# A change to a kernel

A Trainium2 kernel in raw Bass. Each change is traced through the code before it is run; then its result is given, and at the end why.

## The inputs

From the reference program:

~~~python
D_MODEL = 1024
BATCH = 1
SEQ = 512
DEPTH = 2
A_HEAD_DIM = 64
A_Q_HEADS = 8
A_KV_HEADS = 2
WINDOW = 128
ROPE_THETA = 10000.0
B_HEADS = 4
B_HEAD_DIM = 128
B_CONV = 4
B_CHUNK = 64
LRU_WIDTH = D_MODEL
LRU_BLOCKS = 4
LRU_CONV = 4
LRU_C = 8.0
D_FF = 4 * D_MODEL
A_Q_W = A_Q_HEADS * A_HEAD_DIM
A_KV_W = A_KV_HEADS * A_HEAD_DIM
B_W = B_HEADS * B_HEAD_DIM
HYB_SPLITS = (A_Q_W, A_KV_W, A_KV_W, 3 * B_W, B_W, B_HEADS, B_HEADS)
HYB_PROJ = A_Q_W + 2 * A_KV_W + 4 * B_W + 2 * B_HEADS
MIX_W = A_Q_W + B_W
N_HYB = (DEPTH + 1) // 2
N_REC = DEPTH // 2
DN_ALPHA = (2 * DEPTH) ** 0.25
DN_BETA = (8 * DEPTH) ** -0.25
LN_EPS = 1e-5
NORM_EPS = 1e-6
HEAD_DIM = 64
A_GROUPS = ((128, 1), (512, 4), (2048, 16))
A_HEADS_PER_GROUP = 4
A_HEADS = A_HEADS_PER_GROUP * len(A_GROUPS)
A_WIDTH = A_HEADS * HEAD_DIM
B_HEADS_2 = D_MODEL // HEAD_DIM
B_WIDTH = B_HEADS_2 * HEAD_DIM
N_A = DEPTH // 2
N_B = DEPTH - N_A
D_FF_2 = 2816
CONV_W = 3
ROPE_DIM = HEAD_DIM // 4
BLK = 128
def setup_inputs(seed=0):
    out = dict(first_inputs(seed))
    for name, value in second_inputs(seed + 1).items():
        if name != "x":
            out[name + "_2"] = value
    return out
def setup_inputs(seed=0):
    import zlib
    import numpy as np
    out = dict(_drawn_inputs(seed))
    spreads = {}
    factors = {'hyb_sinks': 26.336,
     'hyb_a_log': 3.104,
     'hyb_norm_w': 23.337,
     'rec_b_a': 51.386,
     'rec_b_x': 8.0,
     'conv_b_2': 4.932}
    for name, (base, spread) in spreads.items():
        noise = np.random.default_rng([zlib.crc32(name.encode()), seed]).standard_normal(out[name].shape)
        drawn = base * np.exp(spread * noise) if base else spread * noise
        out[name] = __import__('jax').numpy.asarray(drawn.astype(out[name].dtype))
    for name, factor in factors.items():
        out[name] = (out[name] * factor).astype(out[name].dtype)
    return out
~~~

## The kernel

This version passes the check below. Parts that the changes do not touch are left out, as marked.

~~~python
import numpy as np
import concourse.bass as bass
from concourse import mybir
from contextlib import ExitStack
F = mybir.dt.float32
R = mybir.dt.float32r
ACT = mybir.ActivationFunctionType
ALU = mybir.AluOpType
AXX = mybir.AxisListType.X
T = 512
ALPHA = 4 ** 0.25
STOP = None
VEC_SIZES = [
    ("ln1g", 16), ("ln1b", 16), ("ln2g", 16), ("ln2b", 16), ("ng", 64), ("kvn", 8),
    ("hcw", 48), ("hnw", 1), ("sink", 8), ("alog", 1), ("dtb", 1),
    ("rcw", 32), ("rcb", 8), ("rba", 8), ("rbx", 8), ("lam", 8),
    ("bf", 1), ("fcw", 264), ("fcb", 88),
]
VEC_AT = {}
_n = 0
for _name, _k in VEC_SIZES:
    VEC_AT[_name] = _n
    _n += _k
NVEC = _n
# ... lines 25 to 31 stand in the diff
        out[name] = (at, k)
        at += k
    return out, at
def plan_units():
    plan = [("hyb", i, 8) for i in range(23)] + [("hwo", i, 8) for i in range(8)]
    def mlp(l):
        out = []
        for q in range(4):
            out += [(f"w1_{l}", q * 8 + m, 8) for m in range(8)]
            out += [(f"w2_{l}", q * 8 + m, 8) for m in range(8)]
        return out
    def ffn(l):
        out = []
        for q, n in enumerate((8, 8, 6)):
            out += [(f"up_{l}", 2 * (q * 8 + i) + s, 8) for i in range(n) for s in range(2)]
# ... lines 47 to 53 stand in the diff
    plan += ffn(0)
    plan += [("kvf", i, 8) for i in range(17)] + [("wqb", i, 8) for i in range(8)]
    plan += [("wob", i, 8) for i in range(8)]
    plan += ffn(1)
    return plan
class Program:
    def __init__(self, sems, dsems):
        self.sems = sems
        self.dsems = dsems
        self.q = {e: [] for e in ("pe", "act", "dve", "pool", "sp")}
# ... lines 64 to 67 left out
    def waits(self, e, after):
        out = []
        for t in flat(after):
            if self.seen[e].get(t[0], 0) < t[1]:
                self.seen[e][t[0]] = t[1]
                out.append(t)
        return out
    def op(self, e, fn, *after, inc=True):
        w = self.waits(e, after)
        if inc:
            self.count[e] += 1
        self.q[e].append((w, fn, (e, 1) if inc else None))
        return (e, self.count[e]) if inc else None
    def dma(self, e, out, in_, *after):
        ring = self.dsems[e]
        s = ring[self.ndma[e] % len(ring)]
        self.ndma[e] += 1
        before = self.dlast.get(s)
        w = self.waits(e, [after, before or []])
        self.dlast[s] = (s, (before[1] if before else 0) + 16)
        self.q[e].append((w, lambda g: g.dma_start(out, in_), (s, 16)))
        return self.dlast[s]
    def now(self, *engines):
        return [(e, self.count[e]) for e in engines if self.count[e]]
    def fence(self, *also, engines=("pe", "act", "dve", "pool")):
        j = self.now("pe", "act", "dve", "pool") + list(flat(also))
        for e in engines:
            w = self.waits(e, j)
            if w:
                self.q[e].append((w, None, None))
        return j
    def play(self, e, eng):
        for w, fn, inc in self.q[e]:
            for s, v in w:
                eng.wait_ge(self.sems[s], v)
# ... lines 103 to 105 left out
            if inc is not None:
                ins.then_inc(self.sems[inc[0]], inc[1])
def flat(x):
    if x is None:
        return
    if isinstance(x, tuple) and len(x) == 2 and isinstance(x[0], str):
        yield x
        return
    for y in x:
        yield from flat(y)
def build_program(nc, D):
# ... lines 117 to 125 stand in the diff
        WL = sb("WL", [128, NW, 1024], R)
        X = sb("X", [128, 8, T])
        XH = sb("XH", [128, 8, T], R)
        XL = sb("XL", [128, 8, T], R)
        Y = sb("Y", [128, 8, T])
        TM = sb("TM", [128, 8, T])
        VEC = sb("VEC", [128, NVEC])
        CST = sb("CST", [128, len(SMALL) * 128])
        COL = sb("COL", [128, 256])
        with nc.sbuf_tensor("H", [128, 32, T], R) as H:
            pass
        AR = sb("AR", [128, 32, T])
        PS = [ctx.enter_context(nc.psum_tensor(f"ps{i}", [128, T], F)) for i in range(8)]
        cst = {n: CST[:, 128 * i:128 * i + 128] for i, n in enumerate(SMALL)}
        ident, ones, onesd = cst["ident"], cst["ones"], cst["onesd"]
        def vec(name, i=0, n=1, lo=0, hi=128):
            a = VEC_AT[name] + i
            return VEC[lo:hi, a:a + n]
        def act(out, in_, func, *after, scale=1.0, bias=0.0, accum=None):
            def go(g):
                kw = {} if accum is None else {"accum_out": accum}
                return g.activation(out, in_, func, bias=bias, scale=scale, **kw)
            return p.op("act", go, *after)
        def tt(out, a, b, op, *after, e="dve"):
            return p.op(e, lambda g: g.tensor_tensor(out, a, b, op), *after)
        def ts(out, a, s1, op0, *after, s2=None, op1=ALU.bypass, e="dve"):
            return p.op(e, lambda g: g.tensor_scalar(out, a, s1, s2, op0, op1), *after)
        def stt(out, a, s, b, op0, op1, *after):
            return p.op("dve", lambda g: g.scalar_tensor_tensor(out, a, s, b, op0, op1), *after)
        def copy(out, a, *after, e="dve"):
            return p.op(e, lambda g: g.tensor_copy(out, a), *after)
        def mm(out, lhsT, rhs, start, stop, *after, inc=False):
            return p.op("pe", lambda g: g.matmul(out, lhsT, rhs, start=start, stop=stop), *after, inc=inc)
        def tr(out, in_, idn, *after, inc=False):
            return p.op("pe", lambda g: g.transpose(out, in_, idn), *after, inc=inc)
        def scan(out, a, b, *after):
            return p.op("dve", lambda g: g.tensor_tensor_scan(out, a, b, 0.0, ALU.mult, ALU.add), *after)
# ... lines 163 to 166 left out
        def fill(out, value, *after):
            return p.op("dve", lambda g: g.memset(out, value), *after)
        def f32(ap):
            return ap.bitcast(F)
        def split(h, l, src, *after):
            a = act(h, src, ACT.Copy, *after)
            return [a, tt(l, src, f32(h), ALU.subtract, a, *after)]
        PLAN = plan_units()
        groups, i = [], 0
        while i < len(PLAN):
            name, at, kb = PLAN[i]
# ... lines 178 to 181 left out
        for gi, (name, at, kb, u, n) in enumerate(groups):
# ... lines 183 to 185 left out
        wtok = {}
        wfree = {}
        nx = {"group": 0, "split": 0, "unit": 0}
        def load_group():
            gi = nx["group"]
            if gi >= len(groups):
                return
            nx["group"] += 1
            name, at, kb, u, n = groups[gi]
            free = gread.get(gi - NRAW)
            dst = RAW[:, gi % NRAW, 0:n, 0:kb * 128]
            src = D[name][at:at + n, :, :].rearrange("u p c -> p u c")
            gtok[gi] = p.dma("sp", dst, src, free)
        def split_unit(u):
            if u >= len(PLAN):
                return
            gi, k = where[u]
            kb = PLAN[u][2]
            s = u % NW
            src = RAW[:, gi % NRAW, k, 0:kb * 128]
            wtok[u] = split(WH[:, s, 0:kb * 128], WL[:, s, 0:kb * 128], src, gtok[gi], wfree.get(s))
# ... lines 207 to 214 stand in the diff
                nx["split"] += 1
        def next_unit(name):
            u = nx["unit"]
            assert PLAN[u][0] == name, (PLAN[u], name)
            nx["unit"] += 1
            split_to(u + NW)
            return u
        bank = {"n": 0}
        bfree = {}
        def next_bank(n=4):
            b = bank["n"] % n
            bank["n"] += 1
            return b
        together = []
        def first_units(name, n, xh, xl, xtok):
# ... lines 230 to 234 left out
            toks = {}
            for k in range(kb):
                for i in range(n):
# ... lines 238 to 241 left out
                    wh, wl = WH[:, s, 128 * k:128 * k + 128], WL[:, s, 128 * k:128 * k + 128]
# ... lines 243 to 248 left out
        def unit(name, xh, xl, xtok):
            if together:
                got = together.pop(0)
                assert got[0] == name
                return got[1:]
            u = next_unit(name)
            kb, s = PLAN[u][2], u % NW
            b = next_bank()
            out = PS[b][:, :]
            tok = None
            for k in range(kb):
                wh, wl = WH[:, s, 128 * k:128 * k + 128], WL[:, s, 128 * k:128 * k + 128]
                mm(out, wh, xh[k], k == 0, False, wtok[u] if k == 0 else None, bfree.get(b) if k == 0 else None, xtok[k])
                mm(out, wh, xl[k], False, False)
                tok = mm(out, wl, xh[k], False, k == kb - 1, inc=k == kb - 1)
            wfree[s] = tok
            return b, out, tok
        def unit_tok(name, n, xtok, strided):
# ... lines 267 to 275 left out
            for t in range(4):
# ... lines 277 to 279 left out
                for k in range(8):
                    tk = slice(t, T, 4) if strided else slice(128 * t, 128 * t + 128)
                    wh = WH[:, s:s + n, 128 * k:128 * k + 128]
                    wl = WL[:, s:s + n, 128 * k:128 * k + 128]
# ... lines 284 to 286 left out
                    tok = mm(out, XH[:, k, tk], wl, False, k == 7, inc=t == 3 and k == 7)
            for u in us:
                wfree[u % NW] = tok
            split_to(us[-1] + NW)
            return bs, tok
        def v_pair(dst, name, xtok, strided):
            bs, tok = unit_tok(name, 2, xtok, strided)
            for i, b in enumerate(bs):
                src = PS[b][:, :].rearrange("p (t n c) -> p t n c", t=2, n=2)
# ... lines 296 to 301 stand in the diff
            if m == 0:
                st["s2"] = act(S2, y, ACT.Square, tok, st.get("free"))
                st["s1"] = copy(S1, y, tok, st.get("free"), e="pool") if mean else None
                st["sq"] = {}
                return
            sq = TM[:, 6 + m % 2, :]
            a = act(sq, y, ACT.Square, tok, st["sq"].get(m % 2), st.get("sqfree") if m < 3 else None)
            st["s2"] = tt(S2, S2, sq, ALU.add, a, st["s2"])
            st["sq"][m % 2] = st["s2"]
            if mean:
                st["s1"] = tt(S1, S1, y, ALU.add, tok, st["s1"], e="pool")
        def rstd_of(out, var_psum, scale, eps, *after):
            a = act(out, var_psum, ACT.Ln, *after, bias=eps, scale=scale)
            return act(out, out, ACT.Exp, a, scale=-0.5)
        def stats_end(mean, eps_col):
            S1, S2, RS = TM[:, 0, :], TM[:, 1, :], TM[:, 2, :]
            b2 = next_bank()
            t2 = mm(PS[b2][:, :], onesd, S2, True, True, st["s2"], bfree.get(b2), inc=True)
            if not mean:
                r = rstd_of(RS, PS[b2][:, :], 1.0, eps_col, t2)
                bfree[b2] = r
                st["free"] = t2
                return None, [], r, None
            b1 = next_bank()
            t1 = mm(PS[b1][:, :], onesd, S1, True, True, st["s1"], bfree.get(b1), inc=True)
            a = act(S1, PS[b1][:, :], ACT.Square, t1)
            v = tt(S2, PS[b2][:, :], S1, ALU.subtract, a, t2)
            bfree[b2] = v
            v2 = ts(S2, S2, 0.0, ALU.max, v)
# ... lines 331 to 356 stand in the diff
            pe = p.now("pe")
# ... lines 358 to 370 stand in the diff
            RS = TM[:, 2, :]
            b = next_bank()
            A1, A2, A3, A4 = {}, {}, {}, {}
            for i in range(11):
                if i < 8:
                    t = TM[:, 3 + i % 3, :]
                    A1[i] = stt(t, Y[:, i, :], vec("ng", gi + i), RS, ALU.mult, ALU.mult, r, ytok[i], A2.get(i - 3))
                    A2[i] = xw[i] = tt(X[:, i, :], X[:, i, :], t, ALU.add, A1[i], xw[i], e="pool")
                m = i - 2
                if with_stats and 0 <= m < 8:
                    sq = TM[:, 6 + m % 2, :]
                    A3[m] = act(sq, X[:, m, :], ACT.Square, xw[m], A4.get(m - 2))
                    A4[m] = mm(PS[b][:, :], onesd, sq, m == 0, m == 7, A3[m], bfree.get(b), inc=True)
            if not with_stats:
                return None
# ... lines 386 to 408 stand in the diff
            return base[lo:hi, a:a + k]
        dbg_n = [0]
        def dump(what, *after):
            if "dbg" in D and dbg_n[0] < 16:
                j = p.fence()
                n = dbg_n[0]
                t = p.dma("pool", D["dbg"][n].rearrange("(k p) t -> p k t", p=128), what, j)
                dbg_n[0] += 1
                p.fence(t)
# ... lines 418 to 457 left out
        def attention(jobs, scale, lse=None):
            n = len(jobs)
            S = {}
# ... lines 461 to 517 left out
            def F_(i):
                nk = jobs[i]["nk"]
# ... lines 520 to 531 left out
            for i in range(n + 2):
                if i + 1 < n:
                    A(i + 1)
                if i < n:
                    B(i)
                    C(i)
                if 0 <= i - 1 < n:
                    Dn(i - 1)
                    E_(i - 1)
                    F_(i - 1)
# ... lines 542 to 547 stand in the diff
                xw[m] = stt(X[:, m, :], X[:, m, :], ALPHA, ps, ALU.mult, ALU.add, tok, xw[m])
                bfree[b] = xw[m]
                stat(X[:, m, :], m, xw[m], True)
        def mlp(l, xt):
            hfree = {}
            rfree = {}
            first_units(f"w1_{l}", 3, *XHL, xt)
            for q in range(4):
                ht = []
# ... lines 557 to 580 left out
        def ffn(l, xt):
# ... lines 582 to 585 left out
            for q, n in enumerate((8, 8, 6)):
                ht = []
                o = 16 * (q % 2)
                for m in range(n):
                    g, v = TM[:, 2 + 2 * (i % 2), :], TM[:, 3 + 2 * (i % 2), :]
                    c = []
                    for s, dst in ((0, g), (1, v)):
                        blk = 22 * s + q * 8 + m
                        b, ps, tok = unit(f"up_{l}", *XHL, xt)
                        w = lambda j, blk=blk: vec("fcw", 132 * l + 3 * blk + j)
                        a = conv_psum(dst, ps, w, 3, vec("fcb", 44 * l + blk), tok, rfree.get(i % 2))
                        bfree[b] = a
                        c.append(a)
                    hh, hl = H[:, o + m, :], H[:, o + 8 + m, :]
                    a = act(g, g, ACT.Gelu_apprx_tanh, c[0])
                    a = tt(g, g, v, ALU.mult, a, c[1], e="pool")
                    d = act(hh, g, ACT.Copy, a, hfree.get(q - 2))
                    e = tt(hl, g, f32(hh), ALU.subtract, d, hfree.get(q - 2))
                    rfree[i % 2] = e
# ... lines 605 to 610 stand in the diff
                        yt[m] = act(Y[:, m, :], ps, ACT.Copy, tok)
                    else:
                        yt[m] = tt(Y[:, m, :], Y[:, m, :], ps, ALU.add, tok, yt[m])
                    bfree[b] = yt[m]
                    if q == 2:
                        stat(Y[:, m, :], m, yt[m], False)
                hfree[q] = tok
            return yt
        def hybrid(xt):
            first_units("hyb", 3, *XHL, xt)
            sl = lambda i: AR[:, i, :]
            QKV = [sl(i) for i in range(12)]
            Z = [sl(12 + i) for i in range(4)]
            QA = [sl(16 + i) for i in range(4)]
            KA, VA = sl(20), sl(21)
# ... lines 626 to 634 stand in the diff
            ta = act(r[0], ps[32:36, :], ACT.Identity, tok, bias=vec("dtb", 0, 1, 32, 36))
            bfree[b] = [ta, tb]
            sp = softplus_rows(r[0], r[0], r[1:5], ta)
            ea = act(COL[32:36, 200:201], vec("alog", 0, 1, 32, 36), ACT.Exp)
            g = ts(r[0], r[0], COL[32:36, 200:201], ALU.mult, sp, ea, s2=-1.0, op1=ALU.mult)
            gt = []
            for c in range(4):
                gs = slice(128 * c, 128 * c + 128)
                gt.append(scan(GR[32:36, gs], ones[32:36, :], r[0][:, gs], g))
# ... lines 644 to 650 left out
            zt = []
# ... lines 652 to 656 left out
            for i in range(8):
                sq, rs = TM[:, 2 + i % 2, :], TM[:, 4 + i % 2, :]
                a = act(sq, QKV[i], ACT.Square, qkvt[i], free.get(("s", i % 2)))
                b = next_bank()
                t = mm(PS[b][:, :], ones, sq, True, True, a, bfree.get(b), inc=True)
                free[("s", i % 2)] = t
                rr = rstd_of(rs, PS[b][:, :], 1.0, EPS6, t, free.get(("r", i % 2)))
                bfree[b] = rr
                if i < 4:
                    qkvt[i] = stt(QKV[i], QKV[i], 128 ** -0.5, rs, ALU.mult, ALU.mult, rr)
                else:
# ... lines 668 to 673 stand in the diff
                               TM[:, 6 + i % 2, :], rt[i - 2] if i > 1 else None, b))
            bs, tok = unit_tok("hyb", 1, xt, False)
            bfree[bs[0]] = act(VA, PS[bs[0]][:, :], ACT.Copy, tok)
            p.fence()
            jobs = []
            otok = [None] * 8
            def out_of(j):
                def then(t):
                    otok[j] = split(XH[:, j, :], XL[:, j, :], PS[j][:, :], t)
                return then
            for j in range(4):
                for hp in range(2):
                    h = 4 * hp + j
                    lo = 64 * hp
                    for n in range(4):
                        k0 = max(n - 1, 0)
                        job = dict(q=QA[j][lo:lo + 64, 128 * n:128 * n + 128], k=KA[lo:lo + 64, 128 * k0:128 * n + 128],
                                   nk=128 * (n + 1 - k0), v=[VA[:, 128 * c + lo:128 * c + lo + 64] for c in range(k0, n + 1)],
                                   out=PS[j][lo:lo + 64, 128 * n:128 * n + 128], sink=vec("sink", h),
                                   mask=c0("slide")[:, 256 - 128 * (n + 1 - k0):256])
# ... lines 694 to 710 left out
            I = ident
            for pair in range(2):
# ... lines 713 to 807 left out
                S = {h: [W[h][4][:, 0:128], W[h][4][:, 128:256]] for h in hs}
                VN = {h: [W[h][4][:, 256:384], W[h][4][:, 384:512]] for h in hs}
                for c in range(4):
                    gs = slice(128 * c, 128 * c + 128)
                    for x, h in enumerate(hs):
# ... lines 813 to 817 left out
                        t1 = mm(PS[pb][:, 0:128], f_[:, gs], b_[:, gs], True, c == 0, k.get("vfree"), inc=c == 0)
                        if c:
                            t1 = mm(PS[pb][:, 0:128], c_[:, gs], so, False, True, k["S"], inc=True)
# ... lines 821 to 824 left out
                        t2 = mm(PS[pb + 2][:, gs], vn, d_[:, gs], c == 0, True, v, inc=True)
# ... lines 826 to 832 left out
                for x, h in enumerate(hs):
# ... lines 834 to 837 left out
                    a = act(a_, o, ACT.Square, k["o"])
                    t = mm(PS[pb + 3][:, :], ones, a_, True, True, a, inc=True)
                    r = rstd_of(b_, PS[pb + 3][:, :], 1.0 / 128, EPS6, t)
                    y = stt(c_, o, vec("hnw"), b_, ALU.mult, ALU.mult, r)
                    y = tt(c_, c_, Z[h], ALU.mult, y, e="pool")
                    otok[4 + h] = split(XH[:, 4 + h, :], XL[:, 4 + h, :], c_, y)
                p.fence()
            bfree.clear()
# ... lines 846 to 911 stand in the diff
        def dilated(xt):
            sl = lambda i: AR[:, i, :]
            QA, KA = [sl(i) for i in range(6)], [sl(6 + i) for i in range(6)]
            VA = [sl(12 + i) for i in range(6)]
            c2 = lambda name, lo=0, hi=128: c_of(ARf[:, 18 * T:], at2, name, lo, hi)
            j = p.fence()
            p.fence(p.dma("pool", ARf[:, 18 * T:18 * T + n2], D["c2"], j))
            rt = []
            first_units("qkv", 3, *XHL, xt)
# ... lines 921 to 991 left out
            otok = []
            p.fence()
            for jb in range(6):
                g = jb // 2
                s = c2("sel2", 0, 4)[:, 128 * (jb % 2):128 * (jb % 2) + 128]
                b = PS[jb % 2]
                t = mm(b[:, :], s, Lg[g], True, True, et[g], otok[jb - 2] if jb > 1 else None, inc=True)
                a = tt(OB[jb], OB[jb], b[:, :], ALU.mult, t)
                otok.append(split(XH[:, jb, :], XL[:, jb, :], OB[jb], a))
            p.fence()
            bfree.clear()
# ... lines 1003 to 1041 stand in the diff
                def then(t):
                    otok[jb] = split(XH[:, jb, :], XL[:, jb, :], PS[jb % 4][:, :], t)
                    for job in jobs:
                        if job["jb"] == jb + 4:
                            job["outfree"] = otok[jb]
                return then
            for jb in range(8):
                for hp in range(2):
                    h = 2 * jb + hp
                    lo = 64 * hp
# ... lines 1052 to 1060 stand in the diff
            attention(jobs, 1.0)
            p.fence()
# ... lines 1063 to 1068 stand in the diff
                b, ps, tok = unit(name, XHL[0][:nk], XHL[1][:nk], otok)
                yt.append(act(Y[:, m, :], ps, ACT.Copy, tok))
                bfree[b] = yt[-1]
                stat(Y[:, m, :], m, yt[m], False)
            return yt
        def tail(yt, gi, eps):
            _, _, r, _ = stats_end(False, eps)
            return rms_add(r, gi, yt)
        try:
# ... lines 1078 to 1081 left out
            xt = layer_norm("ln1g", "ln1b", 0)
            stage(1)
            p.fence()
            mlp(0, xt)
            xt = layer_norm("ln2g", "ln2b", 0)
            stage(2)
            p.fence()
            ot = recurrent(xt)
            p.fence()
            mix_out("rwo", 8, ot)
            xt = layer_norm("ln1g", "ln1b", 1)
# ... lines 1093 to 1104 stand in the diff
                    ot = dilated(xt)
                    yt = mix_y("woa", 6, ot)
                else:
                    xt = rms_apply(X, r, "kvn", 0, xw)
                    ot = fox(xt, r)
                    yt = mix_y("wob", 8, ot)
                r = tail(yt, 32 * l + 8, EPS6)
                xt = rms_apply(X, r, "ng", 32 * l + 16, xw)
# ... lines 1113 to 1115 left out
                _, _, r, _ = stats_end(False, EPS6)
# ... lines 1117 to 1123 left out
        for s in p.dlast.values():
            w = p.waits("sp", s)
# ... lines 1126 to 1128 left out
        def _(eng):
            p.play("sp", eng)
        @block.tensor
        def _(eng):
# ... lines 1133 to 1142 left out
def shape_constants():
# ... lines 1144 to 1160 left out
    def tables(half, theta):
        inv = (f(theta) ** (-np.arange(half, dtype=f) / f(half))).astype(f)
        ang = (np.arange(T, dtype=f)[:, None] * inv[None, :]).astype(f)
        cos, sin = np.ones((64, T), f), np.zeros((64, T), f)
        for k in range(2 * half):
            cos[k] = np.cos(ang[:, k % half])
            sin[k] = np.sin(ang[:, k % half])
        return np.tile(cos, (2, 1)), np.tile(sin, (2, 1))
# ... lines 1169 to 1174 left out
    causal = np.zeros((128, 512), f)
# ... lines 1176 to 1181 left out
    for l in range(7):
        b = 1 << l
        lv.append(((i // (2 * b) == j // (2 * b)) & (i // b % 2 == 1) & (j // b % 2 == 0)).astype(f))
    lv = np.concatenate(lv, 1)
    sel = np.zeros((128, 4, 128), f)
    sel2 = np.zeros((128, 2, 128), f)
    for h in range(4):
# ... lines 1189 to 1202 stand in the diff
    import numpy as _np
    import concourse.bacc as _bacc
    from concourse import mybir as _mybir
    from concourse.bass_utils import run_bass_kernel_spmd as _run
    I = {k: _np.asarray(v) for k, v in inputs.items()}
    f = _np.float32
    def units(w, kb=8):
        K, N = w.shape
        a = w.reshape(K // (128 * kb), kb, 128, N // 128, 128).transpose(0, 3, 2, 1, 4)
# ... lines 1212 to 1216 left out
    A = {}
# ... lines 1218 to 1229 left out
    for l in range(2):
        A[f"w1_{l}"] = units(I["mlp_w1"][l])
        A[f"w2_{l}"] = units(I["mlp_w2"][l])
        up = I["w_up_2"][l].reshape(1024, 2, 22, 128).transpose(0, 2, 1, 3).reshape(1024, 5632)
        A[f"up_{l}"] = units(up)
        A[f"dn8_{l}"] = units(I["w_down_2"][l][:2048])
        A[f"dn6_{l}"] = units(I["w_down_2"][l][2048:], 6)
    A["rin"] = units(I["rec_w_in"][0])
    g = []
# ... lines 1239 to 1245 stand in the diff
    A["woa"] = units(I["w_o_a_2"][0], 6)
    w = I["w_kvf_2"]
    A["kvf"] = units(_np.concatenate([pad(w[:, 2048:], 128), w[:, :256], w[:, 1024:2048], w[:, 256:1024]], axis=1))
    A["wqb"] = units(I["w_q_b_2"][0])
    A["wob"] = units(I["w_o_b_2"][0])
    def cols(v):
        return _np.ascontiguousarray(v.reshape(-1, 128).T)
    def taps(v):
        return v.reshape(v.shape[0], -1, 128).transpose(2, 1, 0).reshape(128, -1)
    def at(v, lo):
# ... lines 1256 to 1258 left out
    V = dict(
# ... lines 1260 to 1264 left out
        rbx=cols(I["rec_b_x"]), lam=cols(I["rec_lambda"]), bf=at(I["b_f_2"], 0),
# ... lines 1266 to 1270 left out
    D, arrays = {}, {}
    for name, a in A.items():
        arrays[f"in_{name}"] = a
        D[name] = nc.dram_tensor(f"in_{name}", a.shape, _mybir.dt.from_np(a.dtype), kind="ExternalInput").ap()
    D["out"] = nc.dram_tensor("out_x", (1024, T), F, kind="ExternalOutput").ap()
# ... lines 1276 to 1278 left out
~~~

## The check

Each version is built for the chip and then run in the instruction-level simulator with its race detector on. The run must end, and the outputs must be finite and agree with the reference within bounds. A version can fail by a data race, a semaphore race, a deadlock, NaN or inf, wrong values, a read of memory that it has not written, or a refusal by the build. The simulator fills memory that was never written with NaN and refuses most reads of bytes that still belong to an earlier tile.

## Change 1, to the kernel above

~~~diff
--- before.py
+++ after.py
@@ -25,7 +25,7 @@
 SMALL = ["ident", "onesd", "ones", "rot1", "rot2"]
 C0 = [("cos", 512), ("sin", 512), ("mi", 128), ("ms", 128), ("lv", 896), ("sel", 512), ("slide", 256)]
 C2 = [("cos", 512), ("sin", 512), ("dil1", 256), ("causal", 512), ("dil3", 128), ("sel2", 256)]
-C3 = [("causal", 512), ("seln", 2048)]
+C3 = [("causal", 512)]
 def places(parts):
     at, out = 0, {}
     for name, k in parts:
@@ -47,7 +47,8 @@
             out += [(f"dn{n}_{l}", (q * 8 if n == 8 else 0) + m, n) for m in range(8)]
         return out
     plan += mlp(0)
-    plan += [("rin", i, 8) for i in range(16)] + [("rwg", i, 8) for i in range(4)]
+    plan += [("rin", i, 8) for i in range(8)] + [("rwg", i, 8) for i in range(4)]
+    plan += [("rin", i, 8) for i in range(8, 16)]
     plan += [("rwo", i, 8) for i in range(8)]
     plan += mlp(1)
     plan += [("qkv", i, 8) for i in range(18)] + [("woa", i, 6) for i in range(8)]
@@ -117,9 +118,9 @@
     with ExitStack() as ctx:
         def sb(name, shape, dt=F):
             return ctx.enter_context(nc.sbuf_tensor(name, shape, dt))
-        names = ["pe", "act", "dve", "pool"] + [f"ds{i}" for i in range(6)] + [f"dp{i}" for i in range(6)]
+        names = ["pe", "act", "dve", "pool"] + [f"ds{i}" for i in range(12)] + [f"dp{i}" for i in range(6)]
         sems = {n: ctx.enter_context(nc.semaphore("s_" + n)) for n in names}
-        p = Program(sems, {"sp": [f"ds{i}" for i in range(6)], "pool": [f"dp{i}" for i in range(6)]})
+        p = Program(sems, {"sp": [f"ds{i}" for i in range(12)], "pool": [f"dp{i}" for i in range(6)]})
         NRAW, NW = 3, 4
         RAW = sb("RAW", [128, NRAW, 2, 1024])
         WH = sb("WH", [128, NW, 1024], R)
@@ -207,8 +208,6 @@
             if k == groups[gi][4] - 1:
                 gread[gi] = wtok[u]
                 load_group()
-        for _ in range(NRAW):
-            load_group()
         def split_to(n):
             while nx["split"] < min(n, len(PLAN)):
                 split_unit(nx["split"])
@@ -296,6 +295,8 @@
                 bfree[b] = [act(dst[n][:, 256 * i:256 * i + 256].rearrange("p (t c) -> p t c", t=2),
                                 src[:, :, n, :], ACT.Copy, tok) for n in range(2)]
         XHL = [XH[:, k, :] for k in range(8)], [XL[:, k, :] for k in range(8)]
+        def tables():
+            p.op("act", lambda g: g.preload_act_table_set("natural_log_exp_and_others"), inc=False)
         st = {}
         def stat(y, m, tok, mean):
             S1, S2 = TM[:, 0, :], TM[:, 1, :]
@@ -331,26 +332,37 @@
             r = rstd_of(RS, S2, 1.0, eps_col, v2)
             st["free"] = [r]
             return PS[b1][:, :], t1, r, b1
-        def layer_norm(gname, bname, l):
+        def layer_norm(gname, bname, l, last=False):
             M, mt, r, b1 = stats_end(True, EPS5)
             RS = TM[:, 2, :]
             pe = p.now("pe")
-            toks, A1, A2 = [None] * 8, {}, {}
+            toks, A1, A2, A3, A4, A5 = [None] * 8, {}, {}, {}, {}, {}
+            b = next_bank() if last else None
             for i in range(10):
                 if i < 8:
-                    t = TM[:, 3 + i % 5, :]
-                    A1[i] = tt(t, X[:, i, :], M, ALU.subtract, mt, xw[i], xw[i - 5] if i > 4 else None)
+                    t = TM[:, 3 + i % 3, :]
+                    A1[i] = tt(t, X[:, i, :], M, ALU.subtract, mt, xw[i], A3.get(i - 3))
                     A2[i] = tt(t, t, RS, ALU.mult, A1[i], r, e="pool")
                     if i == 7:
                         bfree[b1] = A1[i]
                 m = i - 1
                 if 0 <= m < 8:
-                    t = TM[:, 3 + m % 5, :]
-                    xw[m] = act(X[:, m, :], t, ACT.Identity, A2[m], scale=vec(gname, 8 * l + m), bias=vec(bname, 8 * l + m))
-                    toks[m] = [act(XH[:, m, :], X[:, m, :], ACT.Copy, xw[m], pe)]
+                    t = TM[:, 3 + m % 3, :]
+                    kw = dict(scale=vec(gname, 8 * l + m), bias=vec(bname, 8 * l + m))
+                    if not last:
+                        toks[m] = [act(XH[:, m, :], t, ACT.Identity, A2[m], pe, **kw)]
+                    A3[m] = xw[m] = act(X[:, m, :], t, ACT.Identity, A2[m], **kw)
+                    if last:
+                        sq = TM[:, 6 + m % 2, :]
+                        A4[m] = act(sq, X[:, m, :], ACT.Square, xw[m], A5.get(m - 2))
+                        A5[m] = mm(PS[b][:, :], onesd, sq, m == 0, m == 7, A4[m], bfree.get(b), inc=True)
                 m = i - 2
-                if 0 <= m < 8:
-                    toks[m].append(tt(XL[:, m, :], X[:, m, :], f32(XH[:, m, :]), ALU.subtract, toks[m][0], pe))
+                if 0 <= m < 8 and not last:
+                    toks[m].append(tt(XL[:, m, :], X[:, m, :], f32(XH[:, m, :]), ALU.subtract, toks[m][0], xw[m], pe))
+            if last:
+                r = rstd_of(RS, PS[b][:, :], 1.0, EPS6, A5[7], A2[7])
+                bfree[b] = r
+                return r
             return toks
         def rms_apply(src, r, gname, gi, srctok):
             RS = TM[:, 2, :]
@@ -358,13 +370,13 @@
             toks, A1 = [None] * 8, {}
             for i in range(10):
                 if i < 8:
-                    t = TM[:, 3 + i % 5, :]
+                    t = TM[:, 3 + i % 3, :]
                     A1[i] = stt(t, src[:, i, :], vec(gname, gi + i), RS, ALU.mult, ALU.mult, r, srctok[i],
-                                toks[i - 5] if i > 4 else None)
+                                toks[i - 3] if i > 2 else None)
                     toks[i] = [act(XH[:, i, :], t, ACT.Copy, A1[i], pe)]
                 m = i - 2
                 if 0 <= m < 8:
-                    t = TM[:, 3 + m % 5, :]
+                    t = TM[:, 3 + m % 3, :]
                     toks[m].append(tt(XL[:, m, :], t, f32(XH[:, m, :]), ALU.subtract, toks[m][0], pe))
             return toks
         def rms_add(r, gi, ytok, with_stats=True):
@@ -386,23 +398,27 @@
             r2 = rstd_of(RS, PS[b][:, :], 1.0, EPS6, A4[7], A1[7])
             bfree[b] = r2
             return r2
+        xw = [None] * 8
+        xin = D["x"].rearrange("(k p) t -> p k t", p=128)
+        xw[0] = p.dma("sp", X[:, 0:1, :], xin[:, 0:1, :])
+        load_group()
+        for m in range(1, 8):
+            xw[m] = p.dma("sp", X[:, m:m + 1, :], xin[:, m:m + 1, :])
+        for _ in range(NRAW - 1):
+            load_group()
+        t_vec = p.dma("pool", VEC[:, :], D["vec"])
         t_cst = p.dma("pool", CST[:, :], D["small"])
-        t_vec = p.dma("pool", VEC[:, :], D["vec"])
-        xw = [None] * 8
-        for h in range(2):
-            t = p.dma("sp", X[:, 4 * h:4 * h + 4, :], D["x"].rearrange("(k p) t -> p k t", p=128)[:, 4 * h:4 * h + 4, :])
-            for m in range(4):
-                xw[4 * h + m] = t
         EPS5, EPS6 = COL[:, 254:255], COL[:, 255:256]
         e1 = fill(EPS5, 1e-5)
         e2 = fill(EPS6, 1e-6)
+        split_to(2)
         xtok = [split(XH[:, m, :], XL[:, m, :], X[:, m, :], xw[m]) for m in range(8)]
         at0, n0 = places(C0)
         Yf = Y[:, :, :].rearrange("p a b -> p (a b)")
         ARf = AR[:, :, :].rearrange("p a b -> p (a b)")
         t_c0 = p.dma("pool", Yf[:, 0:n0], D["c0"])
-        for e in ("act", "dve", "pe", "pool"):
-            w = p.waits(e, [t_cst, t_vec, e1, e2])
+        def hold(e, *toks):
+            w = p.waits(e, toks)
             p.q[e].append((w, None, None))
         def c_of(base, at, name, lo=0, hi=128):
             a, k = at[name]
@@ -542,6 +558,7 @@
                 if 0 <= i - 2 < n:
                     G(i - 2)
         def mix_out(name, nk, otok):
+            tables()
             first_units(name, 3, XHL[0][:nk], XHL[1][:nk], otok)
             for m in range(8):
                 b, ps, tok = unit(name, XHL[0][:nk], XHL[1][:nk], otok)
@@ -605,6 +622,8 @@
                     ht.append(e)
                     i += 1
                 hl_ = [H[:, o + k, :] for k in range(n)], [H[:, o + 8 + k, :] for k in range(n)]
+                if q == 2:
+                    tables()
                 for m in range(8):
                     b, ps, tok = unit(f"dn{n}_{l}", *hl_, ht)
                     if q == 0:
@@ -626,9 +645,8 @@
             GR = sl(22)
             BR = sl(23)
             c0 = lambda name, lo=0, hi=128: c_of(Yf, at0, name, lo, hi)
-            cw = p.waits("pe", t_c0), p.waits("dve", t_c0), p.waits("pool", t_c0)
-            for e, w in zip(("pe", "dve", "pool"), cw):
-                p.q[e].append((w, None, None))
+            for e in ("act", "dve", "pe", "pool"):
+                hold(e, t_cst, t_vec, e1, e2)
             b, ps, tok = unit("hyb", *XHL, xt)
             tb = act(BR[0:4, :], ps[0:4, :], ACT.Sigmoid, tok)
             r = [sl(24 + i)[32:36, :] for i in range(5)]
@@ -668,6 +686,8 @@
                     qkvt[i] = tt(QKV[i], QKV[i], rs, ALU.mult, rr)
                 free[("r", i % 2)] = qkvt[i]
             rt = []
+            for e in ("pe", "dve", "pool"):
+                hold(e, t_c0)
             for i in range(5):
                 b, ps, tok = unit("hyb", *XHL, xt)
                 rt.append(rope(QA[i] if i < 4 else KA, ps, tok, cst["rot1"], c0("cos"), c0("sin"),
@@ -846,66 +866,82 @@
             return otok
         def recurrent(xt):
             sl = lambda i: AR[:, i, :]
-            XR, GA = [sl(i) for i in range(8)], [sl(8 + i) for i in range(8)]
-            A_, B_ = [sl(16 + i) for i in range(8)], [sl(24 + i) for i in range(8)]
+            XR, A_ = [sl(i) for i in range(8)], [sl(8 + i) for i in range(8)]
+            B_, GA = [Y[:, i, :] for i in range(8)], [sl(16 + i) for i in range(8)]
             nl = COL[:, 0:8]
             a = ts(COL[:, 8:16], vec("lam", 0, 8), -1.0, ALU.mult)
             a = softplus_rows(nl, COL[:, 8:16], [COL[:, 16 + 8 * i:24 + 8 * i] for i in range(4)], a)
             nlt = ts(nl, nl, -8.0, ALU.mult, a)
             p8 = COL[:, 48:56]
             nlt = ts(p8, nl, -1.0, ALU.mult, nlt)
-            xrt, gat = [], []
+            xrt, xs = [], []
             first_units("rin", 3, *XHL, xt)
             for m in range(8):
                 b, ps, tok = unit("rin", *XHL, xt)
                 w = lambda j, m=m: vec("rcw", 4 * m + j)
                 xrt.append(conv_psum(XR[m], ps, w, 4, vec("rcb", m), tok))
                 bfree[b] = xrt[-1]
-            for m in range(8):
-                b, ps, tok = unit("rin", *XHL, xt)
-                gat.append(act(GA[m], ps, ACT.Gelu_apprx_tanh, tok))
-                bfree[b] = gat[-1]
-            pe = p.now("pe")
-            xs = [split(XH[:, m, :], XL[:, m, :], XR[m], xrt[m], pe) for m in range(8)]
-            for which in range(2):
-                for half in range(2):
+                HH, HL = H[:, 16 + m, :], H[:, 24 + m, :]
+                xs.append(split(HH, HL, XR[m], xrt[m]))
+            rt, it = {}, {}
+            last = None
+            for half in range(2):
+                for which in range(2):
                     u = next_unit("rwg")
                     s = u % NW
                     for mo in range(4):
                         m = 4 * half + mo
-                        blk = m // 2
                         b = next_bank()
                         for k in range(2):
-                            kk = 2 * blk + k
+                            kk = 2 * (m // 2) + k
                             c = 128 * (2 * mo + k)
                             wh, wl = WH[:, s, c:c + 128], WL[:, s, c:c + 128]
-                            mm(PS[b][:, :], wh, XH[:, kk, :], k == 0, False, wtok[u], bfree.get(b), xs[kk])
-                            mm(PS[b][:, :], wh, XL[:, kk, :], False, False)
-                            tok = mm(PS[b][:, :], wl, XH[:, kk, :], False, k == 1, inc=k == 1)
+                            mm(PS[b][:, :], wh, H[:, 16 + kk, :], k == 0, False, wtok[u], bfree.get(b), xs[kk])
+                            mm(PS[b][:, :], wh, H[:, 24 + kk, :], False, False)
+                            last = mm(PS[b][:, :], wl, H[:, 16 + kk, :], False, k == 1, inc=k == 1)
                         dst = (A_ if which == 0 else B_)[m]
-                        t = act(dst, PS[b][:, :], ACT.Sigmoid, tok, bias=vec("rba" if which == 0 else "rbx", m))
+                        t = act(dst, PS[b][:, :], ACT.Sigmoid, last, bias=vec("rba" if which == 0 else "rbx", m))
                         bfree[b] = t
                         if which == 0:
-                            xs[m] = [xs[m], t]
+                            rt[m] = t
                         else:
-                            xrt[m] = tt(XR[m], XR[m], dst, ALU.mult, t, xs[m], e="pool")
-                    wfree[s] = tok
-            at, bt = [], []
-            for m in range(8):
-                t = act(B_[m], A_[m], ACT.Tanh, nlt, xrt[m], xs[m], scale=p8[:, m:m + 1])
-                a = act(A_[m], A_[m], ACT.Exp, t, nlt, scale=nl[:, m:m + 1])
+                            it[m] = tt(XR[m], XR[m], dst, ALU.mult, t, xs[m], e="pool")
+                    wfree[s] = last
+            gat, ht, at, bt = {}, {}, {}, {}
+            def gate(m):
+                b, ps, tok = unit("rin", *XHL, xt)
+                gat[m] = act(GA[m], ps, ACT.Copy, tok, last)
+                bfree[b] = gat[m]
+            def decay(m):
+                t = act(B_[m], A_[m], ACT.Tanh, nlt, it[m], rt[m], scale=p8[:, m:m + 1])
+                at[m] = act(A_[m], A_[m], ACT.Exp, t, nlt, scale=nl[:, m:m + 1])
                 q = TM[:, 2 + m % 2, :]
-                c = tt(q, A_[m], A_[m], ALU.mult, a, bt[m - 2] if m > 1 else None)
-                bt.append(stt(B_[m], q, 1.0, B_[m], ALU.add, ALU.mult, c, t))
-                at.append(a)
+                c = tt(q, A_[m], A_[m], ALU.mult, at[m], bt.get(m - 2))
+                bt[m] = stt(B_[m], q, 1.0, B_[m], ALU.add, ALU.mult, c, t)
+            def root(m):
+                a = act(B_[m], B_[m], ACT.Sqrt, bt[m])
+                a = tt(B_[m], B_[m], XR[m], ALU.mult, a, it[m], e="pool")
+                ht[m] = scan(XR[m], A_[m], B_[m], a, at[m])
+            for m in range(4):
+                gate(m)
+                decay(2 * m)
+                decay(2 * m + 1)
+            for m in range(4, 8):
+                gate(m)
+                root(2 * m - 8)
+                root(2 * m - 7)
             pe = p.now("pe")
-            otok = []
-            for m in range(8):
-                a = act(B_[m], B_[m], ACT.Sqrt, bt[m])
-                a = tt(B_[m], B_[m], XR[m], ALU.mult, a, xrt[m], e="pool")
-                a = scan(XR[m], A_[m], B_[m], a, at[m])
-                a = tt(XR[m], XR[m], GA[m], ALU.mult, a, gat[m])
-                otok.append(split(XH[:, m, :], XL[:, m, :], XR[m], a, pe))
+            otok, ga, y = [None] * 8, {}, {}
+            for i in range(10):
+                if i < 8:
+                    ga[i] = act(GA[i], GA[i], ACT.Gelu_apprx_tanh, gat[i])
+                    y[i] = tt(XR[i], XR[i], GA[i], ALU.mult, ga[i], ht[i], e="pool")
+                m = i - 1
+                if 0 <= m < 8:
+                    otok[m] = [act(XH[:, m, :], XR[m], ACT.Copy, y[m], pe)]
+                m = i - 2
+                if 0 <= m < 8:
+                    otok[m].append(tt(XL[:, m, :], XR[m], f32(XH[:, m, :]), ALU.subtract, otok[m][0], y[m], pe))
             return otok
         at2, n2 = places(C2)
         at3, n3 = places(C3)
@@ -1003,39 +1039,48 @@
             return otok
         def fox(xt, r):
             sl = lambda i: AR[:, i, :]
-            QA, KA = [sl(i) for i in range(8)], [sl(8 + i) for i in range(8)]
-            VA = [sl(16 + i) for i in range(8)]
-            c3 = lambda name, lo=0, hi=128: c_of(ARf[:, 24 * T:], at3, name, lo, hi)
-            j = p.fence()
-            p.fence(p.dma("pool", ARf[:, 24 * T:24 * T + n3], D["c3"], j))
+            QZ, KC = [sl(i) for i in range(16)], [sl(16 + i) for i in range(16)]
+            VA = [Y[:, i, :] for i in range(8)]
+            j = p.now("pe", "act", "dve", "pool")
+            zt = p.op("pool", lambda g: g.memset(AR[:, 0:16, :], 0.0), j)
+            z1 = p.op("pool", lambda g: g.memset(AR[64:65, 0:16:2, :], 1.0), zt)
+            z2 = p.op("pool", lambda g: g.memset(AR[0:1, 1:16:2, :], 1.0), zt)
+            mask = TM[:, 7, :]
+            tmk = p.dma("pool", mask, D["c3"], j)
             first_units("kvf", 3, *XHL, xt)
             b, ps, tok = unit("kvf", *XHL, xt)
-            CR = Y[0:16, 0, :]
-            rr = [Y[0:16, 1 + i, :] for i in range(5)]
-            a = act(rr[0], ps[0:16, :], ACT.Identity, tok, bias=vec("bf", 0, 1, 0, 16))
+            CR = TM[0:16, 6, :]
+            rr = [VA[3 + i][0:16, :] for i in range(5)]
+            a = act(rr[0], ps[0:16, :], ACT.Identity, tok, j, bias=vec("bf", 0, 1, 0, 16))
             bfree[b] = a
             a = ts(rr[0], rr[0], -1.0, ALU.mult, a)
             a = softplus_rows(rr[0], rr[0], rr[1:5], a)
-            a = ts(rr[0], rr[0], -1.0, ALU.mult, a)
             one = fill(rr[1], 1.0, a)
             ct = scan(CR, rr[1], rr[0], a, one)
+            kt = {}
             for i in range(8):
                 if i == 2:
+                    hold("act", ct)
                     for v in range(0, 8, 2):
                         v_pair(VA[v:v + 2], "kvf", xt, False)
                 b, ps, tok = unit("kvf", *XHL, xt)
-                bfree[b] = act(KA[i], ps, ACT.Copy, tok)
+                kt[i] = [act(KC[2 * i], ps, ACT.Copy, tok, j), copy(KC[2 * i + 1], ps, tok, j)]
+                bfree[b] = kt[i]
+            t1 = p.dma("pool", AR[64:65, 16:32:2, :], CR[0:16:2, :], ct, kt.values())
+            t2 = p.dma("pool", AR[0:1, 17:32:2, :], CR[1:16:2, :], ct, kt.values())
             xq = rms_apply(X, r, "ng", 32, xw)
+            CC = COL[:, 32:96]
+            b = next_bank()
+            for n in range(4):
+                t = mm(PS[b][:, 16 * n:16 * n + 16], CR[:, 128 * n:128 * n + 128], ident[0:16, 0:16], True, True,
+                       ct, bfree.get(b), inc=n == 3)
+            bfree[b] = ts(CC, PS[b][:, 0:64], -1.0, ALU.mult, t, j)
             first_units("wqb", 3, *XHL, xq)
             for i in range(8):
                 b, ps, tok = unit("wqb", *XHL, xq)
-                bfree[b] = act(QA[i], ps, ACT.Copy, tok, scale=0.125)
-            p.fence()
-            CC = COL[:, 32:96]
-            for n in range(4):
-                t = mm(PS[0][:, 16 * n:16 * n + 16], CR[:, 128 * n:128 * n + 128], ident[0:16, 0:16], True, True, ct, inc=n == 3)
-            a = copy(CC, PS[0][:, 0:64], t)
-            p.fence()
+                bfree[b] = [act(QZ[2 * i][0:64, :], ps[0:64, :], ACT.Copy, tok, z1, z2, scale=0.125),
+                            ts(QZ[2 * i + 1][64:128, :], ps[64:128, :], 0.125, ALU.mult, tok, z1, z2)]
+            p.fence(t1, t2, tmk)
             jobs = []
             otok = [None] * 8
             def out_of(jb):
@@ -1052,9 +1097,8 @@
                     for n in range(4):
                         nk = 128 * (n + 1)
                         jobs.append(dict(
-                            q=QA[jb][lo:lo + 64, 128 * n:128 * n + 128], k=KA[jb][lo:lo + 64, 0:nk], nk=nk,
-                            more=(c3("seln", 0, 16)[:, 128 * h:128 * h + 128], CR[:, 0:nk]),
-                            cq=CC[:, 16 * n + h:16 * n + h + 1], mask=c3("causal")[:, 512 - nk:512],
+                            q=QZ[h][:, 128 * n:128 * n + 128], k=KC[h][:, 0:nk], nk=nk,
+                            cq=CC[:, 16 * n + h:16 * n + h + 1], mask=mask[:, 512 - nk:512],
                             v=[VA[jb][:, 128 * c + lo:128 * c + lo + 64] for c in range(n + 1)],
                             out=PS[jb % 4][lo:lo + 64, 128 * n:128 * n + 128], jb=jb))
                 jobs[-1]["then"] = out_of(jb)
@@ -1063,6 +1107,7 @@
             bfree.clear()
             return otok
         def mix_y(name, nk, otok):
+            tables()
             yt = []
             first_units(name, 3, XHL[0][:nk], XHL[1][:nk], otok)
             for m in range(8):
@@ -1093,12 +1138,9 @@
             stage(3)
             p.fence()
             mlp(1, xt)
-            layer_norm("ln2g", "ln2b", 1)
+            r = layer_norm("ln2g", "ln2b", 1, last=True)
             stage(4)
             p.fence()
-            for m in range(8):
-                stat(X[:, m, :], m, xw[m], False)
-            _, _, r, _ = stats_end(False, EPS6)
             for l in range(2):
                 if l == 0:
                     xt = rms_apply(X, r, "ng", 0, xw)
@@ -1189,14 +1231,11 @@
         sel[h, h, :] = 1
         sel[32 + h, h, :] = 1
         sel2[h, h // 2, 64 * (h % 2):64 * (h % 2) + 64] = 1
-    seln = np.zeros((128, 16, 128), f)
-    for h in range(16):
-        seln[h, h, :] = -1
     cos, sin = tables(32, 10000.0)
     c0 = dict(cos=cos, sin=sin, mi=mi, ms=ms, lv=lv, sel=sel.reshape(128, -1), slide=slide)
     cos, sin = tables(8, 500000.0)
     c2 = dict(cos=cos, sin=sin, dil1=dil1, causal=causal, dil3=dil3, sel2=sel2.reshape(128, -1))
-    c3 = dict(causal=causal, seln=seln.reshape(128, -1))
+    c3 = dict(causal=causal)
     return small, *(np.ascontiguousarray(np.concatenate([c[n] for n, _ in parts], 1), dtype=f)
                     for c, parts in ((c0, C0), (c2, C2), (c3, C3)))
 def kernel(**inputs):
@@ -1239,7 +1278,7 @@
     for w in (I["rec_w_a"][0], I["rec_w_x"][0]):
         a = w.reshape(4, 2, 128, 2, 128).transpose(0, 3, 2, 1, 4).reshape(2, 4, 128, 256)
         g.append(a.transpose(0, 2, 1, 3).reshape(2, 128, 1024))
-    A["rwg"] = _np.ascontiguousarray(_np.concatenate(g, 0))
+    A["rwg"] = _np.ascontiguousarray(_np.stack(g, 1).reshape(4, 128, 1024))
     A["rwo"] = units(I["rec_w_out"][0])
     w = I["w_qkv_a_2"][0]
     A["qkv"] = units(_np.concatenate([w[:, :384], w[:, 1536:], w[:, 384:1536]], axis=1))
~~~

### Trace

1. The hunks in order.
   - C3 loses `seln`.
   - PLAN moves `rwg` between `rin` 0-7 and `rin` 8-15.
   - The sp ring grows from 6 to 12 semaphores.
   - The early group loads move after `xw[0]`.
   - `tables()` is added: an ACT table preload with no increment.
   - `layer_norm` and `rms_apply` rotate TM 3..5 instead of 3..7. `last=True` adds a sum of squares in one more PSUM bank.
   - Start-up waits move into `hold` calls in `hybrid`.
   - `recurrent` puts B_ in Y, GA in AR 16-23 and its split input in H 16-31.
   - `fox` uses zero-padded QZ (AR 0-15), KC (AR 16-31), VA in Y, CR in TM 6 and the mask in TM 7.
   - `rwg` is packed with `stack(g, 1)`.

2. Start-up. The sp queue issues xw0, group 0, xw1..xw7 and groups 1 and 2. That is 11 DMAs on 12 semaphores, so none is reused yet. Later, `before` makes sp wait for the old value, so each count of 16 belongs to one DMA. `split_to(2)` needs `gtok[0]`, which is already set. The `xtok` splits read only X, under `xw[m]`. VEC, CST and the EPS columns are first needed in `hybrid`; `hold(e, t_cst, t_vec, e1, e2)` precedes its first printed use, the `bias=vec("dtb", ...)` activation.

3. Could the c0 constants in Y be read before `t_c0`? The new `hold(e, t_c0)` stands just before `rope`, the first printed `c0(...)` read. Lines 644 to 656 are left out and now precede that wait; the verdict does not rest on them.

4. `layer_norm`, slots. At i=0, 1, 2 the temporaries are TM 3, 4, 5. At i=3 TM 3 is reused under `A3.get(0)`, set in trip 1 by the later of the two ACT reads. At i=7, TM 4 waits for A3[4], set in trip 5. XL now reads X and XH, under `xw[m]` and `toks[m][0]`, so it no longer holds the temporary.

5. `last=True`. `stats_end` takes two banks and `next_bank()` a third, guarded by `bfree.get(b)`. TM 6 and 7 alternate, and A5[m-2] frees each before A4[m] writes. A5 runs from start at m=0 to stop at m=7. `rstd_of(RS, ..., A5[7], A2[7])` overwrites RS only after its last Pool reader. The removed stat loop computed the same mean of squares.

6. `rms_apply`. At i=3, `toks[0]` must contain the XL subtract: it is appended in trip 2 (m=0), before trip 3 reads the list. A second call in `fox` reuses TM 3..5, but DVE has already waited for each earlier ACT copy in order to make its XL, and its own XL reads are covered because PE waits for the XL tokens before the `kvf` matmuls, whose `tok` DVE waits for in `copy(KC[2 * i + 1], ps, tok, j)`.

7. `recurrent`, memory. H's context closes before AR is allocated, and both take 64 KiB per partition. Does GA (AR 16-23) then overwrite the split in H 16-23? If they share bytes, `act(GA[m], ps, ACT.Copy, tok, last)` waits for the last `rwg` matmul, which itself follows every HH and HL read. XR and A_ fill AR 0-15, and HL is not overwritten there.

8. `recurrent`, units. The loop takes half 0 which 0, half 0 which 1, then half 1. `stack(g, 1)` on two (2,128,1024) arrays gives the same order of half, then which. The first `rin` loop takes 8 units, `rwg` 4, and the gates the other 8. Slot reuse passes through `wfree[s] = last`.

9. `recurrent`, arithmetic. Tanh overwrites B_[m] only after `it[m]`, its reader. Decays run 0..7 in gates 0..3, roots 0..7 in gates 4..7. At m=7 the roots are 6 and 7, so all eight `ht` exist. XH is rewritten only after `pe = p.now("pe")`, which is taken after the last gate.

10. `fox`, the removed fence. `j` holds all four engines' counts. Pool waits on it before the memset and the mask DMA; ACT waits on it in the `rr[0]` activation, so later ACT writes to Y and KC are covered. DVE has it at the first `copy(KC[1], ps, tok, j)`; its scan already follows the `rr[0]` activation through its input. Row scratch in Y 3..7 ends at `ct`, and `hold("act", ct)` precedes the first `v_pair`.

11. `fox`, algebra. Without the removed negation, CR is the cumulative softplus, which is minus the log decay. For head 0, QZ rows 0..63 hold q, row 64 holds 1 and the rest 0; KC[0] row 64 gets CR[0], giving minus C_k. Head 1 uses row 0 and rows 64..127. CC is -CR, the positive C_q. Signs agree with `seln` and the old `cq`. The row DMAs wait for `ct` and all of `kt`, and `p.fence(t1, t2, tmk)` precedes attention.

12. Operand forms. `CR[0:16:2, :]` steps partitions only in dim 0 and moves 8 rows of 512; the destination steps inside partition 64, 8 by 512. Both sides hold 4096 elements. The Trainium skill does not say whether the unequal ranks need a reshape.

13. The riskiest pair is `act(KC[2 * i], ps, ...)` with `copy(KC[2 * i + 1], ps, ...)`. Both wait only for `tok` and read all quadrants of one bank from two engines. The Trainium skill's PSUM page says that ScalarE and VectorE reads of one bank × quadrant collide on silicon. Neither writes the bank, no value depends on their order, and the next matmul waits for both through `bfree[b] = kt[i]`. As a memory race this has no write; a detector that counts reads against reads would report it. The QZ pair reads partitions 0-63 and 64-127, in different quadrants.

14. TM 6 and 7 during attention. CR is consumed before the fence, but the mask must last. Attention's working buffers are in lines left out, so a clash cannot be judged.

15. Weighing. Every printed reuse has a token, and slots and signs work out. The one exposed place is step 13, two unordered reads of one bank. It would count only as a bank conflict between reads. Next come the mask in TM 7 and the row DMA form. The riskiest new write, GA over H, is closed by the wait on `last`. The forecast is a pass, with a bank conflict as the main alternative.

Verdict before the run: it passes the check (chance of passing: 62 in 100).

### Result

The version failed with a data race.

~~~text
PsumBankConflict: PSUM bank conflict (core 0): DVE READ(ps0) and the earlier Activation READ(ps0) both use PSUM bank 0, partitions 0-31, and nothing orders them: the earlier instruction is Activation instruction #1180 and engine DVE is only synchronized with Activation instructions through #1179.
Prior Instruction I-15185 : ACT Activation wait:S[s_pe]>=760 out=[dt.float32@AR_set+8192:[[16384, 128], [1, 512]]] in=[dt.float32@ps0_set:[[512, 128], [1, 512]], 0, 1, 0] func=ActivationFunctionType.Copy  update:S[s_act]++1
Current Instruction I-19664 : DVE TensorCopy wait:S[s_pe]>=760 out=[dt.float32@AR_set+8704:[[16384, 128], [1, 512]]] in=[dt.float32@ps0_set:[[512, 128], [1, 512]]]  update:S[s_dve]++1
~~~

## Trying a fix

Step 13 names this pair. Offsets 8192 and 8704 in AR are slots 16 and 17, so trip i = 0 writes `KC[0]` and `KC[1]`. Both reads of `ps0` wait only for `s_pe` 760; DVE knows Activation through #1179, and the other read is #1180. The copy needs that token.

~~~diff
--- before.py
+++ after.py
@@ -1065,5 +1065,6 @@
                         v_pair(VA[v:v + 2], "kvf", xt, False)
                 b, ps, tok = unit("kvf", *XHL, xt)
-                kt[i] = [act(KC[2 * i], ps, ACT.Copy, tok, j), copy(KC[2 * i + 1], ps, tok, j)]
+                a = act(KC[2 * i], ps, ACT.Copy, tok, j)
+                kt[i] = [a, copy(KC[2 * i + 1], ps, tok, j, a)]
                 bfree[b] = kt[i]
             t1 = p.dma("pool", AR[64:65, 16:32:2, :], CR[0:16:2, :], ct, kt.values())
~~~

The token `a` makes DVE wait for the ACT read in all eight trips, and `bfree[b] = kt[i]` still holds back the next matmul. No cycle arises, since ACT needs nothing from that copy. The QZ pair stays in separate quadrants, and the message names partitions 0-31. The main remaining risks are the mask in TM 7 beside attention's left-out buffers and the row DMAs, so a pass is likely but not assured. Chance of passing: 80 in 100.

The patched version passed the check.

The run confirms that the token `a` closes the conflict, and the row DMAs and the mask in TM 7 drew no report; the patched version was not run on a chip. The patch cures the fault and adds no more order than the pair needs. It gives up the overlap of the two bank reads and nothing else of the change.

## Why change 1 failed

The rule that decides the case is on the Trainium skill's PSUM page: two engines may not use one bank × quadrant at once, reads against reads included. The page measured such read pairs raising `PSUM_COLLISION`, mostly with wrong data, so a chip would be exposed to the same harm. Before change 1 a single `act(KA[i], ps, ACT.Copy, tok)` read the bank, so no second reader needed a token.

The trace in hindsight. Step 13 failed. It found the exact pair and cited the collision rule, then set the finding aside with "As a memory race this has no write".

It granted that a detector counting reads against reads would report the pair, but left open whether the check has one. The page that it cited includes reads against reads, and the printed `copy(..., ps, tok, j)` lacks the activation's token; that was enough to decide before the run. Step 15 repeats the error by saying that the place "would count only as a bank conflict between reads"; that is the failure itself.

Step 13's view of the QZ pair is right, and the patched version leaves that pair alone. The doubts of steps 12 and 14, the row DMA form and the mask in TM 7, were no fault for the check: both stand unchanged in the patched version. Step 4 has a small slip that decides nothing: XL subtracted XH from X before change 1 too, so it never held the temporary. What changed is that XH is now computed from the temporary.

To carry over. When a change splits the evacuation of one PSUM bank between ScalarE and VectorE, check that a token orders the two accesses or that their 32-partition quadrants differ. Two reads conflict too, and a shared matmul wait or a joint `bfree` does not order them.
